# A change to a kernel

A Trainium2 kernel in raw Bass. Each change is traced through the code before it is run; then its result is given, and at the end why.

## The inputs

From the reference program:

~~~python
D_MODEL = 1024
BATCH = 1
SEQ = 256
DEPTH = 2
CHUNK = 64
EPS = 1e-6
ROPE_BASE = 10000.0
RET_HEADS = 4
RET_DIM = 128
RET_VDIM = 128
ATT_HEADS = 8
ATT_DIM = 64
ATT_LEFT_CHUNKS = 8
REL_CLIP = 128
REL_SIZE = CHUNK - 1 + REL_CLIP + 1
SB_HEADS = 16
SB_DIM = 64
SB_BLOCK = 128
N_EXPERTS = 16
N_GROUPS = 4
TOP_K = 2
D_EXPERT = 512
N_EVEN = (DEPTH + 1) // 2
N_ODD = DEPTH // 2
RET_W = RET_HEADS * RET_DIM
RET_VW = RET_HEADS * RET_VDIM
ATT_W = ATT_HEADS * ATT_DIM
EVEN_IN = 2 * RET_W + 2 * RET_VW + 3 * ATT_W
EVEN_MIX = RET_VW + ATT_W
EVEN_SPLITS = (RET_W, 2 * RET_W, 2 * RET_W + RET_VW, 2 * RET_W + 2 * RET_VW,
               2 * RET_W + 2 * RET_VW + ATT_W, 2 * RET_W + 2 * RET_VW + 2 * ATT_W)
SB_W = SB_HEADS * SB_DIM
ODD_IN = 3 * SB_W
HEAD_DIM = 64
N_A_LAYERS = DEPTH // 2
N_B_LAYERS = DEPTH - N_A_LAYERS
MEM_LEN = 256
MEM_HEADS = 4
MEM_W = MEM_HEADS * HEAD_DIM
RWKV_HEADS = (D_MODEL - MEM_W) // HEAD_DIM
RWKV_W = RWKV_HEADS * HEAD_DIM
BLOCK = 128
def setup_inputs(seed=0):
    out = dict(first_inputs(seed))
    for name, value in second_inputs(seed + 1).items():
        if name != "x":
            out[name + "_2"] = value
    return out
def setup_inputs(seed=0):
    import zlib
    import numpy as np
    out = dict(_drawn_inputs(seed))
    spreads = {}
    factors = {'att_q_norm_g': 8.0,
     'att_k_norm_g': 3.64,
     'ffn_pre_norm_2': 4.765,
     'mix_norm_2': 3.517,
     'ffn_post_norm_2': 5.769,
     'mem_norm_2': 8.0,
     'mem_q_norm_2': 8.0,
     'mem_k_norm_2': 8.0,
     'a_w_up_2': 5.368,
     'a_a0_2': 3.176,
     'a_kk_scale_2': 64.0,
     'a_k_a_2': 6.016,
     'a_lnx_g_2': 52.633,
     'a_lnx_b_2': 64.0,
     'b_q_norm_2': 8.0,
     'kv_norm_2': 22.355,
     'kv_k_norm_2': 21.697,
     'rel_bias_2': 17.36}
    for name, (base, spread) in spreads.items():
        noise = np.random.default_rng([zlib.crc32(name.encode()), seed]).standard_normal(out[name].shape)
        drawn = base * np.exp(spread * noise) if base else spread * noise
        out[name] = __import__('jax').numpy.asarray(drawn.astype(out[name].dtype))
    for name, factor in factors.items():
        out[name] = (out[name] * factor).astype(out[name].dtype)
    return out
~~~

## The kernel

This version passes the check below. Parts that the changes do not touch are left out, as marked.

~~~python
from contextlib import ExitStack
import math
import numpy as np
import concourse.bass as bass
from concourse import mybir
F32 = mybir.dt.float32
F32R = mybir.dt.float32r
BF16 = mybir.dt.bfloat16
U32 = mybir.dt.uint32
ALU = mybir.AluOpType
ACT = mybir.ActivationFunctionType
AX = mybir.AxisListType
P = 128
T = 256
NT = T // P
D = 1024
KD = D // P
EPS = 1e-6
LNX_EPS = 64e-5
NEG = -1e30
RAW = 3
PIECE = 2048
CHUNK = 64
EVEN_W = 3584
ODD_W = 3072
A_W = 2816
SHIFT_TILES = 20
NE = 16
DFF = 2816
HC = 256
MOE_CHUNKS = NE * 512 // HC
FFN_CHUNKS = DFF // HC
ADA_W = 6 * D
ADA_HALF = ADA_W // 2
# ... lines 35 to 40 stand in the diff
    i = np.arange(P)
    c = {}
    same = (i[:, None] // CHUNK) == (i[None, :] // CHUNK)
    jj, tt = i[:, None], i[None, :]
    lower = np.array([[float(j < e) for j in range(4)] for e in range(4)]).reshape(1, 16)
    keep = np.concatenate([
        np.eye(P), np.ones((P, P)), np.where(jj >= tt, -1.0, 0.0), -np.ones((P, P)),
        (jj <= tt) & same, same, (i < 64)[:, None], (i >= 64)[:, None], np.repeat(lower, P, 0)], 1).astype(f)
    lv = [((jj >> (l + 1)) == (tt >> (l + 1))) & (((jj >> l) & 1) == 0) & (((tt >> l) & 1) == 1)
          for l in range(6)]
    rw_masks = np.concatenate(lv[1:] + [lv[0], lv[0].T, (jj < tt) & same], 1).astype(f)
    tok = np.arange(T)
    dec = []
    for h in range(4):
        lg = np.log(1.0 - 2.0 ** (-5.0 - h))
        m = np.exp(lg * np.abs(tok[None, :] - tok[:, None])) * (128.0 ** -0.5)
        m = m * ((tok[:, None] // CHUNK) <= (tok[None, :] // CHUNK))
        dec.append(np.concatenate([m[:P], m[P:, P:]], 1))
    inv = (10000.0 ** (-np.arange(0, 128, 2, dtype=np.float32) / np.float32(128))).astype(f)
    ang = (tok.astype(f)[:, None] * inv[None, :]).astype(f)
    rope = np.concatenate([np.cos(ang).reshape(2, P, 64).transpose(1, 0, 2).reshape(P, 128),
                           np.sin(ang).reshape(2, P, 64).transpose(1, 0, 2).reshape(P, 128)], 1)
    am = np.where((tok[None, :] // CHUNK) <= (tok[:, None] // CHUNK), 0.0, NEG)
    even = np.concatenate([np.concatenate(dec, 1), rope, am[:P, :P][::-1], am[P:][::-1]], 1).astype(f)
# ... lines 65 to 83 left out
class Plan:
# ... lines 85 to 94 left out
    def add(self, kind, what, free):
# ... lines 96 to 104 left out
    def ada(self, row, third):
        self.ada_order.append((len(self.pieces), row, third))
        self.add("ada", ADA_PER_ROW * row + third, ("ada_used", len(self.ada_order)))
    def gemm(self, name, width, cols=256, between=()):
        g = dict(base=self.gemm_chunks, n=-(-width // 512), width=width, pieces=[], cols=cols, split=self.split)
        between = list(between)
        for o in range(0, width, cols):
            self.split += 1
            g["pieces"].append(len(self.pieces))
            self.add("gemm", (name, o), ("w_lo", self.split))
# ... lines 115 to 122 left out
    def swiglu(self, name, n):
# ... lines 124 to 130 left out
        for kind, c in order:
            self.split += 1
            self.add(kind, (name, c), ("w_lo", self.split))
        self.swi_chunks += n
def plan():
    p = Plan()
    for row in range(KD):
        p.ada(row, 0)
    p.gemm("even_in", EVEN_W, between=[(row, third) for row in range(KD) for third in (1, 2)])
# ... lines 140 to 160 left out
SPLITS = {"n_even": 4, "even_mix": 4, "n_moe0": 4, "n_odd": 4, "odd_mix": 4, "n_moe1": 4, "n_pre0": 4, "n_mem0": 4,
# ... lines 162 to 164 left out
SPLIT_OF = {"even_in": "n_even", "even_out": "even_mix", "odd_in": "n_odd", "odd_out": "odd_mix", "mem0": "n_mem0",
            "a_in": "n_mix0", "a_out": "a_mix", "kv": "n_kv", "mem1": "n_mem1", "b_q": "n_mix1", "b_out": "b_mix"}
HT, XN, PROJ, ROWS, WORK = 0, 2048, 4096, 11264, 15360
POOL = 24576
NORMS = ["n_even", "n_moe0", "n_odd", "n_moe1", "n_pre0", "n_mem0", "n_mix0", "n_post0", "n_kv", "n_pre1",
         "n_mem1", "n_mix1", "n_post1"]
JOB_BASE = {"att": 0, "mem0": 16, "mem1": 24, "dil": 32}
def build(nc, a, out):
    ctx = ExitStack()
    with ctx:
# ... lines 175 to 177 left out
        def sem(name):
            if name not in sems:
                sems[name] = ctx.enter_context(nc.semaphore(name))
            return sems[name]
        scratch_bias = nc.dram_tensor("bias_rows", [20, 512], F32, kind="Internal").ap()
# ... lines 183 to 185 left out
        h_hi = sb("h_hi", [P, KD, T], F32R)
        h_lo = sb("h_lo", [P, KD, T], F32R)
# ... lines 188 to 192 left out
        gcols = sb("gcols", [P, 13, KD])
        rcols = sb("rcols", [P, 50])
        omu = sb("omu", [P, SHIFT_TILES])
        mcols = sb("mcols", [P, 2, 4, KD])
        mgain = sb("mgain", [P, 4, KD])
        cact = sb("cact", [P, KD])
# ... lines 199 to 201 left out
        router_w = sb("router_w", [P, KD, NE])
        router_b = sb("router_b", [P, NE])
        psum = ctx.enter_context(nc.psum_tensor("psum", [P, 8, 512], F32))
        def bank(b, n=1):
            return psum[:, b, :] if n == 1 else psum[:, b:b + n, :].rearrange("p b n -> p (b n)")
        def view(off, *dims):
            n = int(np.prod(dims))
            v = pool[:, off:off + n]
            if len(dims) == 2:
                return v.rearrange("p (a b) -> p a b", a=dims[0])
            if len(dims) == 3:
                return v.rearrange("p (a b c) -> p a b c", a=dims[0], b=dims[1])
            return v
        off = 0
        K = {}
        for nm, w in (("ident", 128), ("ones", 128), ("neg_from", 128), ("neg_ones", 128), ("chunk_incl", 128),
                      ("head_ones", 128), ("head_cols", 2), ("lower", 16)):
# ... lines 219 to 221 left out
        hT = view(HT, KD, T)
# ... lines 223 to 247 left out
        NGAIN = {"n_even": mgain[:, 0, :], "n_moe0": mgain[:, 1, :], "n_odd": mgain[:, 2, :],
# ... lines 249 to 252 left out
        NSHIFT = {"n_even": mcols[:, 0, 0, :], "n_moe0": mcols[:, 0, 2, :], "n_odd": mcols[:, 1, 0, :],
                  "n_moe1": mcols[:, 1, 2, :]}
        XSEEN = {"n_even": 0, "n_moe0": 1, "n_odd": 2, "n_moe1": 3, "n_pre0": 4, "n_mem0": 0, "n_mix0": 5,
                 "n_post0": 6, "n_kv": 7, "n_pre1": 7, "n_mem1": 0, "n_mix1": 8, "n_post1": 9}
        proj_e = view(PROJ, NT, EVEN_W)
        decay_t = view(WORK, 4, 384)
        rope_c = view(WORK + 1536, NT, 64)
        rope_s = view(WORK + 1664, NT, 64)
        att_ban = view(WORK + 1792, 384)
        qk_t = view(WORK + 2176, 8, T)
        ret_s = view(WORK + 4224, 2, 384)
        att_p = view(WORK + 4992, 2, 768)
        att_pt = view(WORK + 6528, 768)
        anti = view(WORK + 7296, P)
        rot_a = view(WORK + 4992, 2, 512)
        rot_b = view(WORK + 6016, 2, 512)
# ... lines 269 to 271 left out
        qf = view(PROJ, KD, T)
        kf = view(PROJ + 2048, KD, T)
        v_o = view(PROJ + 4096, NT, D)
        SBW = WORK
# ... lines 276 to 280 left out
        comb_b = view(WORK, NE, T)
        hid = [view(WORK + 4096, 2, HC), view(WORK + 4608, 2, HC)]
        comb_t = view(WORK + 5120, T)[0:NE, :]
        ada1 = view(WORK + 6144, ADA_HALF)
        rt = view(WORK + 5376, 512)
# ... lines 286 to 288 left out
        mem_kv = view(WORK, NT, 512)
# ... lines 290 to 292 left out
        W = [view(WORK + 1536 * i, 6, T) for i in range(6)]
        Wf = [view(WORK + 1536 * i, 1536) for i in range(6)]
        Fr, Fk, Fv = F[:, 0:6, :], F[:, 6:12, :], F[:, 12:18, :]
        rw_reset = view(XN, T)
        v_tok, b_tok, k_tok = (view(WORK + 1536 * i, NT, 768) for i in range(3))
        TT = view(ROWS, 6, 4, P)
        U = view(WORK + 6144, NT, 768)
# ... lines 300 to 314 left out
        kd = view(WORK, NT, 768)
        q_d = view(PROJ + 3072, NT, D)
        qd_t = view(PROJ + 5120, 8, T)
        def bias_dil(g, h, t):
            o = WORK + 384 * (4 * g + h)
# ... lines 320 to 389 left out
        def _(sp):
# ... lines 391 to 403 left out
            def static_piece(n):
# ... lines 405 to 409 left out
                if kind == "ada":
                    src = a["ada_w"][0].rearrange("(p t) n -> p (t n)", t=KD)
# ... lines 412 to 427 left out
                else:
# ... lines 429 to 431 left out
                    load(n, src, 2 if kind == "down" else KD)
            ada_1 = a["ada_w"][1].rearrange("(p t) (h n) -> p t h n", t=KD, h=2)
            def ada_half(t, h, before):
                src = ada_1[:, t, h, :]
                sp.wait_ge(sem("ada_used"), ADA_PIECES + before)
                sp.dma_start(ada1, src).then_inc(sem("ada1_landed"), 16)
            def moe(name):
# ... lines 439 to 446 left out
                with sp.Fori(0, loops - 1) as i:
                    for q in range(4):
                        r = 2 + 3 * q
                        for j, (kind, e, half) in enumerate((("gate", 2 * i + 2 + (q + 1) // 2, (q + 1) % 2),
# ... lines 451 to 454 left out
                            load(first + r + j, src, 2 if kind == "down" else KD)
# ... lines 456 to 481 left out
        def _(pl):
            pl.dma_start(cact[:, :], a["c"].rearrange("a (p t) -> p (a t)", t=KD)).then_inc(sem("c_in"), 16)
            pl.dma_start(x[:, :, :], a["x"].rearrange("a (t p) d -> p (a t) d", p=P)).then_inc(sem("x_in"), 16)
            pl.dma_start(keep[:, :], a["c_keep"]).then_inc(sem("keep_in"), 16)
            pl.dma_start(gcols[:, :, :], a["gain_cols"].rearrange("p (n k) -> p n k", k=KD)).then_inc(sem("cols_in"), 16)
# ... lines 487 to 498 left out
            hot = view(WORK + 2176, 4, 512)
            pl.dma_start(hot[:, 0:2, :], a["c_hot_rel"].rearrange("(k p) n -> p k n", p=P)).then_inc(sem("hot_in"), 16)
            pl.dma_start(hot[0:32, 2, :], a["c_hot_t5"]).then_inc(sem("hot_in"), 16)
            pl.dma_start(hot[0:12, 3, :], a["c_ban"]).then_inc(sem("hot_in"), 16)
            pl.dma_start(view(WORK + 4224, 2, 8), a["rel_t"].rearrange("(k p) n -> p k n", p=P)).then_inc(sem("hot_in"), 16)
            pl.dma_start(view(WORK + 4240, 12)[0:32, :], a["rel_bias_2"]).then_inc(sem("hot_in"), 16)
            pl.dma_start(view(WORK, 2176), a["c_even"]).then_inc(sem("even_in"), 16)
            pl.wait_ge(sem("bias_rows"), 2)
            pl.dma_start(scratch_bias[0:8, :], view(WORK + 4256, 512)[0:8, :]).then_inc(sem("bias_out"), 16)
            pl.dma_start(scratch_bias[8:20, :], view(WORK + 4768, 512)[0:12, :]).then_inc(sem("bias_out"), 16)
# ... lines 509 to 521 left out
            for h in range(8):
                for t in range(NT):
                    b_ = bias_att(h, t)
                    pl.tensor_tensor(b_, b_, att_ban[:, 0:P] if t == 0 else att_ban[:, P:384], ALU.add)\
# ... lines 526 to 532 left out
            pl.wait_ge(sem("norm_T"), 4 * (NORMS.index("n_mix0") + 1))
# ... lines 534 to 572 left out
        for nm, bl in TRS.items():
# ... lines 574 to 579 left out
        def _(pe):
            def transposes(nm, *ready):
                for r in ready:
                    pe.wait_ge(sem(r[0]), r[1])
                for i, (srcs, _) in enumerate(TRS[nm]):
                    B = TR_BASE[nm] + i
                    e = B - 4
                    if e >= 0:
                        pe.wait_ge(sem("tr_act" if e % 2 == 0 else "tr_dve"), e // 2 + 1)
                    for k, src in enumerate(srcs):
                        m = pe.transpose(bank(4 + B % 4)[:, P * k:P * k + P], src, ident)
                    m.then_inc(sem("tr_done"), 1)
            def transposed(nm):
                na, nd = tr_counts(nm)
                if na > 0:
                    pe.wait_ge(sem("tr_act"), na)
                if nd > 0:
                    pe.wait_ge(sem("tr_dve"), nd)
            def norm(nm):
                n = NORMS.index(nm)
                pe.wait_ge(sem("norm_xn"), 2 * (n + 1))
                for b in range(4):
                    for k in range(2):
                        for t in range(NT):
                            j = 2 * b + k
# ... lines 605 to 610 stand in the diff
                g = PL.gemms[nm]
                split = SPLIT_OF[nm]
                pe.wait_ge(sem("h_split_lo"), SPLIT_BASE[split] + SPLITS[split])
                for c in range(g["n"]):
                    G = g["base"] + c
                    kind = gemm_dst(nm, c)[0]
                    if G >= 4:
                        for e in EVAC[G - 4]:
                            pe.wait_ge(sem(e[0]), e[1])
                    pair, cols = 2 * (G % 4), g["cols"]
                    ks = PIECE // cols
                    for o in range(512 * c, min(512 * c + 512, g["width"]), cols):
                        n = g["split"] + o // cols
                        pe.wait_ge(sem("w_lo"), n + 1)
                        wh, wl = (w[:, n % 3, :].rearrange("p (k n) -> p k n", k=ks) for w in (w_hi, w_lo))
                        lo = o - 512 * c
                        for f in range(2):
                            fs = slice(P * f, P * f + P)
                            dst = bank(pair + lo // 256)[:, T * f:T * f + T] if kind in ("feat", "shift") else \
                                bank(pair + f)[:, lo:lo + cols]
                            for k in range(ks):
                                for q, (wt, ht) in enumerate(((wh, h_hi), (wh, h_lo), (wl, h_hi))):
                                    lhs, rhs = (wt[:, k, fs], ht[:, k, :]) if kind in ("feat", "shift") else \
                                        (ht[:, k, fs], wt[:, k, :])
                                    m = pe.matmul(dst, lhs, rhs, start=k == 0 and q == 0, stop=k == ks - 1 and q == 2)
                        m.then_inc(sem("w_used"), 1)
            def swiglu(nm):
                s = PL.swi[nm]
                G0, U0 = s["base"], s["split"]
                def zero_products(start):
                    for b in range(4):
                        m = pe.matmul(bank(b), zbf[:, :], spread, start=start, stop=not start, skip_group_check=True)
                    if not start:
                        m.then_inc(sem("sums_done"), 1)
                def gate_up(c, q, n, j, r):
                    pe.wait_ge(sem("w_lo"), U0 + n + 1)
                    pe.wait_ge(sem("silu_done" if j == 0 else "hid_ready"), max(G0 + c, 1) if isinstance(c, int) else G0 + c)
                    wh, wl = (w[:, (U0 + r) % 3, :].rearrange("p (k n) -> p k n", k=KD) for w in (w_hi, w_lo))
                    for f in range(2):
                        for k in range(KD):
# ... lines 651 to 653 left out
                            m = pe.matmul(o, wl[:, k, fs], h_hi[:, k, :], start=False, stop=k == KD - 1)
                    m.then_inc(sem("w_used"), 1)
                def down(c, q, n, r):
# ... lines 657 to 660 left out
                    for f in range(2):
                        for t in range(NT):
                            ts = slice(P * t, P * t + P)
                            for h in range(2):
                                o, hs = bank(2 * t + h), slice(512 * h, 512 * h + 512)
                                for lhs, rhs in ((hh, wh), (hh, wl), (hl, wh)):
                                    m = pe.matmul(o, lhs[:, f, ts], rhs[:, f, hs], start=False, stop=False,
                                                  skip_group_check=True)
# ... lines 669 to 685 left out
                last = s["n"] - 1
                down(last, last % 4, 3 * last + 2, 2)
# ... lines 688 to 723 left out
                                m = pe.transpose(bank(4, 2)[:, P * k:P * k + P],
                                                 att_p[:, (j - 1) % 2, o:o + P], ident)
                                k += 1
                        m.then_inc(sem("att_pt"), 1)
            def modulation(layer, columns, rows):
                def sums(col, n):
                    third, o = col // PIECE, col % PIECE
                    return acc_0[third][:, o:o + n] if layer == 0 else acc[:, col:col + n]
                for j in columns:
                    for k in range(KD):
                        m = pe.matmul(bank(4)[:, KD * j + k:KD * j + k + 1], sums(D * (0, 1, 3, 4)[j] + P * k, P),
                                      K["ones"][:, 0:1], start=True, stop=True)
                m.then_inc(sem("mod_cols"), 1)
                for j in rows:
                    for h in range(2):
                        m = pe.matmul(bank(2 * j + h), K["ones"], sums(D * (2, 5)[j] + 512 * h, 512),
                                      start=True, stop=True)
                if rows:
                    m.then_inc(sem("mod_rows"), 1)
            pe.wait_ge(sem("keep_in"), 16)
            pe.wait_ge(sem("hot_in"), 80)
            hot = view(WORK + 2176, 4, 512)
            for k in range(2):
                m = pe.matmul(bank(6)[0:8, :], view(WORK + 4224, 2, 8)[:, k, :], hot[:, k, :], start=k == 0, stop=k == 1)
# ... lines 748 to 755 stand in the diff
            pe.wait_ge(sem("ada_used"), ADA_PIECES)
            for e in moved("even_in", 6) + moved("even_in", 5) + moved("even_in", 4) + moved("even_in", 3):
                pe.wait_ge(sem(e[0]), e[1])
            modulation(0, (2, 3), (0, 1))
            pe.wait_ge(sem("rotated"), 1)
            pe.wait_ge(sem("mod_moved"), 2)
            pe.wait_ge(sem("mod_rows_in"), 2)
            transposes("ret_qk")
            transposed("ret_qk")
            for h in range(5):
                if h < 4:
                    if h > 1:
                        pe.wait_ge(sem("ret_decayed"), h - 1)
                    o = bank(h % 2)
                    pe.matmul(o[:, 0:T], qk_t[:, 4 + h, 0:P], qk_t[:, h, :], start=True, stop=True)
                    pe.matmul(o[:, T:T + P], qk_t[:, 4 + h, P:T], qk_t[:, h, P:T], start=True, stop=True)\
                      .then_inc(sem("ret_scores"), 1)
                if h >= 1:
                    g = h - 1
                    pe.wait_ge(sem("ret_decayed"), g + 1)
                    if g > 1:
                        pe.wait_ge(sem("ret_moved"), g - 1)
                    o = bank(2 + g % 2)
                    v = proj_e[:, :, D + P * g:D + P * g + P]
# ... lines 780 to 790 left out
            def router(layer):
                pe.wait_ge(sem("x_new"), 1 + 2 * layer)
                for t in range(NT):
                    for k in range(KD):
                        m = pe.matmul(bank(4)[:, NE * t:NE * t + NE], hT[:, k, P * t:P * t + P], router_w[:, k, :],
                                      start=k == 0, stop=k == KD - 1)
# ... lines 797 to 803 left out
                    m = pe.matmul(bank(e // 2)[:, T * (e % 2):T * (e % 2) + T],
                                  bc(ident[0:NE, e:e + 1], [NE, P]), comb_t, start=True, stop=True)
                    if e % 2:
                        m.then_inc(sem("comb_ps"), 1)
                pe.wait_ge(sem("comb_act"), 4 * (layer + 1))
                pe.wait_ge(sem("comb_dve"), 4 * (layer + 1))
            norm("n_moe0")
            router(0)
            swiglu("moe0")
            pe.wait_ge(sem("ada_used"), ADA_PIECES + ADA_HALVES)
            pe.wait_ge(sem("x_new"), 2)
            modulation(1, (0, 1, 2, 3), (0, 1))
            norm("n_odd")
            gemm("odd_in")
            for e in moved("odd_in", 5):
                pe.wait_ge(sem(e[0]), e[1])
            for s_ in range(18):
                if s_ < 16:
                    h = s_
                    half = slice(64 * (h % 2), 64 * (h % 2) + 64)
                    kk, qq = kf[half, h // 2, :], qf[half, h // 2, :]
                    if h > 1:
                        pe.wait_ge(sem("sb_soft"), h - 1)
                    if h > 1:
# ... lines 828 to 836 stand in the diff
                        if not last:
                            m.then_inc(sem("sb_z"), 1)
                if 1 <= s_ <= 16:
                    h = s_ - 1
                    pe.wait_ge(sem("sb_masked"), h + 1)
                    o, sp_ = bank(2 + h % 2), sb_sp[h % 2]
                    pe.matmul(o[:, 0:P], K["neg_from"], sp_[:, 0:P], start=False, stop=False, skip_group_check=True)
                    pe.matmul(o[:, P:T], K["neg_from"], sp_[:, P:T], start=False, stop=False, skip_group_check=True)
                    pe.matmul(o[:, P:T], K["neg_ones"], sp_[:, T:T + P], start=False, stop=False,
                              skip_group_check=True)
                    pe.matmul(o[:, T:T + P], K["neg_from"], sp_[:, T:T + P], start=False, stop=True,
                              skip_group_check=True).then_inc(sem("sb_sums"), 1)
                if s_ >= 2:
                    h = s_ - 2
                    pe.wait_ge(sem("sb_weights"), h + 1)
                    if h > 1:
                        pe.wait_ge(sem("sb_out"), h - 1)
                    o, av = bank(4 + h % 2), sb_a[h % 2]
                    v = v_o[:, :, 64 * h:64 * h + 64]
                    pe.matmul(o[:, 0:64], av[:, 0:P], v[:, 0, :], start=True, stop=True)
                    pe.matmul(o[:, 64:128], av[:, P:T], v[:, 0, :], start=True, stop=False)
                    pe.matmul(o[:, 64:128], av[:, T:T + P], v[:, 1, :], start=False, stop=True)\
                      .then_inc(sem("sb_pv"), 1)
            transposes("odd_mix", ("sb_out", 16))
# ... lines 861 to 1027 left out
            transposed("b_mix")
            gemm("b_out")
            norm("n_post1")
            swiglu("post1")
        @block.scalar
        def _(act):
            done = [0]
            def step(ins):
                done[0] += 1
                ins.then_inc(sem("act_step"), 1)
                act.wait_ge(sem("act_step"), done[0])
            def norm(nm):
                n = NORMS.index(nm)
                if nm == "n_even":
                    act.wait_ge(sem("x_in"), 16)
                elif nm == "n_mem0":
                    act.wait_ge(sem("mem_in"), 16)
                elif nm == "n_mem1":
                    act.wait_ge(sem("mem_in"), 32)
                if XSEEN[nm] > 0:
                    act.wait_ge(sem("x_new"), XSEEN[nm])
                if 2 * n > 0:
                    act.wait_ge(sem("norm_xn"), 2 * n)
                for t in range(NT):
                    act.activation(xn[:, t, :], NSRC[nm][:, t, :], ACT.Square, accum_out=ss[:, t:t + 1])\
# ... lines 1053 to 1058 stand in the diff
                    shift = NSHIFT[nm][:, j:j + 1] if nm in NSHIFT else 0.0
                    act.activation(hT[:, j, :], bank(b)[:, T * (j % 2):T * (j % 2) + T], ACT.Identity, bias=shift,
                                   scale=NGAIN[nm][:, j:j + 1]).then_inc(sem("norm_act"), 1)
            def gemm(nm):
                g = PL.gemms[nm]
                count = len(g["pieces"])
                for k in range(1, min(3, count)):
                    split_piece(nm, k, k)
                for c in range(g["n"]):
                    G = g["base"] + c
                    kind, dst = gemm_dst(nm, c)
                    if 2 * c + 3 < count:
                        split_piece(nm, 2 * c + 3, 2 * c + 3)
                    if not kind.startswith("resid"):
                        act.wait_ge(sem("w_used"), PL.done_at[G])
                    ps = bank(2 * (G % 4))
                    if kind == "copy":
                        d = dst[:, 0, :]
                        act.activation(d, ps[:, 0:d.shape[1]], ACT.Copy).then_inc(sem("ev_act"), 1)
                    elif kind == "feat":
                        act.activation(flat(dst[:, 0:2, :]), ps, ACT.Copy,
                                       scale=0.125 if c < 2 else 1.0).then_inc(sem("ev_act"), 1)
                    elif kind == "kv":
                        for lo, hi, d, o in KV_PARTS[c]:
                            m = act.activation(d[:, 0, o:o + hi - lo], ps[:, lo:hi], ACT.Copy)
# ... lines 1084 to 1147 left out
                    J = base + j
                    if j < len(jobs):
                        segs = job(*jobs[j])[0]
                        n = segs[0]["n"]
                        act.wait_ge(sem("att_logits"), J + 1)
                        if J > 1:
                            act.wait_ge(sem("att_pt"), J - 1)
                        src = bank(2 * (j % 2), 2).rearrange("p (s n) -> p s n", n=T)[:, 0:len(segs), 0:n]
                        dst = att_p[:, j % 2, :].rearrange("p (s n) -> p s n", n=T)[:, 0:len(segs), 0:n]
                        act.activation(dst, src, ACT.Exp, bias=nmax[:, j % 2:j % 2 + 1],
                                       accum_out=esum[:, j % 4:j % 4 + 1]).then_inc(sem("att_exp"), 1)
                    if j >= 1:
                        J1 = J - 1
                        nb = sum(len(sg["v"]) for sg in job(*jobs[j - 1])[0])
                        act.wait_ge(sem("att_pt"), J1 + 1)
                        if J1 > 0:
                            act.wait_ge(sem("att_pv"), J1)
                        act.activation(att_pt[:, 0:P * nb], bank(4, 2)[:, 0:P * nb], ACT.Copy)\
                           .then_inc(sem("att_pts"), 1)
            act.wait_ge(sem("cols_in"), 80)
            act.wait_ge(sem("keep_in"), 16)
            act.wait_ge(sem("c_in"), 16)
            act.activation(csilu[:, :], cact[:, :], ACT.Silu).then_inc(sem("silu_done"), 1)
            def modulation(layer):
# ... lines 1172 to 1179 stand in the diff
            act.wait_ge(sem("ev_dve"), 7)
            act.activation(proj_e[:, :, 1536:2048], proj_e[:, :, 1536:2048], ACT.Silu).then_inc(sem("even_gate"), 1)
            modulation(0)
            transposes("ret_qk")
            for h in range(4):
                act.wait_ge(sem("ret_pv"), h + 1)
                act.activation(xn[:, :, P * h:P * h + P], bank(2 + h % 2)[:, 0:T].rearrange("p (t n) -> p t n", t=NT),
                               ACT.Copy).then_inc(sem("ret_moved"), 1)
            heads(0)
            heads(1)
            transposes("att_qk")
            attention("att")
            split_piece("even_out", 0, 0)
            transposes("even_mix")
            split_h("even_mix")
            gemm("even_out")
            def router(layer):
                act.wait_ge(sem("router_ps"), layer + 1)
                act.activation(rt_sc, bank(4)[:, 0:2 * NE], ACT.Sigmoid).then_inc(sem("router_sig"), 1)
                for b in range(0, 8, 2):
                    act.wait_ge(sem("comb_ps"), 8 * layer + b + 1)
                    act.activation(flat(comb_b[:, 2 * b:2 * b + 2, :]), bank(b), ACT.Copy).then_inc(sem("comb_act"), 1)
            split_piece("moe0", 0, 0)
            norm("n_moe0")
# ... lines 1204 to 1207 left out
            modulation(1)
# ... lines 1209 to 1332 left out
            transposes("dil_q")
            attention("mem1")
            attention("dil")
            split_piece("b_out", 0, 0)
            transposes("b_mix")
            split_h("b_mix")
            gemm("b_out")
            split_piece("post1", 0, 0)
            norm("n_post1")
            split_h("n_post1")
            swiglu("post1")
        @block.vector
        def _(dve):
            done = [0]
            def step(ins):
                done[0] += 1
                ins.then_inc(sem("dve_step"), 1)
                dve.wait_ge(sem("dve_step"), done[0])
            def norm(nm):
                n = NORMS.index(nm)
                dve.wait_ge(sem("norm_ss"), 2 * (n + 1))
                step(dve.tensor_scalar(var, ss, 1.0 / D, EPS, ALU.mult, ALU.add))
                dve.reciprocal(var, var).then_inc(sem("norm_var"), 1)
                dve.wait_ge(sem("norm_rstd"), n + 1)
# ... lines 1357 to 1362 stand in the diff
                    if nm in NSHIFT:
                        m = dve.tensor_scalar(hT[:, j, :], bank(b)[:, T * (j % 2):T * (j % 2) + T], NGAIN[nm][:, j:j + 1],
                                              NSHIFT[nm][:, j:j + 1], ALU.mult, ALU.add)
                    else:
                        m = dve.tensor_scalar(hT[:, j, :], bank(b)[:, T * (j % 2):T * (j % 2) + T], NGAIN[nm][:, j:j + 1], None, ALU.mult)
                    m.then_inc(sem("norm_dve"), 1)
            def gemm(nm):
                g = PL.gemms[nm]
                count = len(g["pieces"])
                for k in range(1, min(3, count)):
                    split_piece(nm, k, k)
                for c in range(g["n"]):
                    G = g["base"] + c
                    kind, dst = gemm_dst(nm, c)
                    if 2 * c + 3 < count:
                        split_piece(nm, 2 * c + 3, 2 * c + 3)
                    dve.wait_ge(sem("w_used"), PL.done_at[G])
                    pair = 2 * (G % 4)
                    ps = bank(pair + 1)
                    if kind == "copy":
                        d = dst[:, 1, :]
                        dve.tensor_copy(d, ps[:, 0:d.shape[1]]).then_inc(sem("ev_dve"), 1)
                    elif kind == "feat":
                        dve.tensor_scalar(flat(dst[:, 2:4, :]), ps, 0.125 if c < 2 else 1.0, None, ALU.mult)\
# ... lines 1387 to 1391 left out
                    elif kind == "shift":
                        for f in range(4):
                            n = 4 * c + f
                            dve.wait_ge(sem("shift_mu"), n - n % 2 + 2)
                            m = dve.scalar_tensor_tensor(
                                out=F[:, n, :], in0=bank(pair + f // 2)[:, T * (f % 2):T * (f % 2) + T],
                                scalar=omu[:, n:n + 1], in1=sh_tmp[n % 4][:, 0:T], op0=ALU.mult, op1=ALU.add)
                            m.then_inc(sem("shift_mixed"), 1)
                    else:
                        cols = slice(512 * c, 512 * c + 512)
                        both = psum[:, pair:pair + 2, :]
                        if kind == "resid_g":
                            row = grow[dst[0]][0][:, cols].unsqueeze(1)
                            step(dve.tensor_tensor(xn[:, :, cols], both, bc(row, [P, NT, 512]), ALU.mult))
                            m = dve.tensor_tensor(x[:, :, cols], x[:, :, cols], xn[:, :, cols], ALU.add)
                        else:
                            m = dve.tensor_tensor(x[:, :, cols], x[:, :, cols], both, ALU.add)
# ... lines 1409 to 1420 left out
            def heads(n, parts, width, gains, scale=1.0):
                col = 0
                for v in parts:
                    H = v.shape[1]
                    sq = pool[:, XN:XN + H * width].rearrange("p (h d) -> p h d", h=H) if n > 1 else \
                        pool[:, WORK + 4992:WORK + 4992 + H * width].rearrange("p (h d) -> p h d", h=H)
                    step(dve.tensor_tensor(sq, v, v, ALU.mult))
                    m = dve.tensor_reduce(hss[:, col:col + H], sq, AX.X, ALU.add)
# ... lines 1429 to 1432 left out
                step(dve.tensor_scalar(hvar, hss, 1.0 / width, EPS, ALU.mult, ALU.add))
# ... lines 1434 to 1467 left out
            def split_piece(nm, r, n):
# ... lines 1469 to 1473 left out
                if nm == "even_in":
                    ada_piece(KD + n)
# ... lines 1476 to 1485 left out
            def swiglu(nm):
# ... lines 1487 to 1505 left out
                def ada_part(i, q):
                    dve.wait_ge(sem("ada1_landed"), 32 * i + 16 * q + 16)
                    half = acc[:, q * ADA_HALF:(q + 1) * ADA_HALF]
                    dve.scalar_tensor_tensor(out=half, in0=ada1, scalar=csilu[:, bass.ds(i, 1)], in1=half,
                                             op0=ALU.mult, op1=ALU.add).then_inc(sem("ada_used"), 1)
# ... lines 1511 to 1536 left out
                    ada_part(loops, 1)
                dve.wait_ge(sem("sums_done"), s["no"] + 1)
                for t in range(NT):
                    ps = bank(2 * t, 2)
                    if moe:
                        step(dve.tensor_tensor(xn[:, t, :], ps, grow[int(nm[-1])][1], ALU.mult))
                        m = dve.tensor_tensor(x[:, t, :], x[:, t, :], xn[:, t, :], ALU.add)
                    else:
                        m = dve.scalar_tensor_tensor(out=x[:, t, :], in0=ps, scalar=0.5, in1=x[:, t, :],
                                                     op0=ALU.mult, op1=ALU.add)
                    m.then_inc(sem("x_new" if t else "x_part"), 1)
            def mod_cols(layer, halves, n):
                dve.wait_ge(sem("mod_cols"), n)
                for j in halves:
                    m = dve.tensor_copy(mcols[:, layer, 2 * j:2 * j + 2].rearrange("p j k -> p (j k)"),
                                        bank(4)[:, 2 * KD * j:2 * KD * j + 2 * KD])
                step(m)
                for j in halves:
                    m = dve.scalar_tensor_tensor(out=mgain[:, 2 * layer + j, :], in0=mcols[:, layer, 1 + 2 * j, :],
                                                 scalar=1.0, in1=gcols[:, layer + 2 * j, :], op0=ALU.add, op1=ALU.mult)
                m.then_inc(sem("mod_moved"), 1)
            def ada_piece(n):
                no, row, third = PL.ada_order[n]
                dve.wait_ge(sem(f"landed{PL.pieces[no]['slot']}"), PL.pieces[no]["landed"])
                if row > 0:
# ... lines 1562 to 1582 stand in the diff
                ada_piece(n)
            dve.wait_ge(sem("ev_act"), 7)
            dve.wait_ge(sem("ev_dve"), 7)
            dve.wait_ge(sem("even_in"), 16)
            dve.wait_ge(sem("bias_out"), 32)
            for t in range(NT):
                v = proj_e[:, t, 0:1024].rearrange("p (h d) -> p h d", h=8)
                x1, x2 = v[:, :, 0:64], v[:, :, 64:128]
                co = bc(rope_c[:, t, :].unsqueeze(1), [P, 8, 64])
                si = bc(rope_s[:, t, :].unsqueeze(1), [P, 8, 64])
                r = [z.rearrange("p (h d) -> p h d", h=8) for z in (rot_a[:, 0, :], rot_a[:, 1, :],
                                                                    rot_b[:, 0, :], rot_b[:, 1, :])]
                dve.tensor_tensor(r[0], x1, co, ALU.mult)
                dve.tensor_tensor(r[1], x2, si, ALU.mult)
                dve.tensor_tensor(r[2], x1, si, ALU.mult)
                step(dve.tensor_tensor(r[3], x2, co, ALU.mult))
                dve.tensor_tensor(x1, r[0], r[1], ALU.subtract)
                step(dve.tensor_tensor(x2, r[2], r[3], ALU.add))
            dve.memset(tiny[:, 160:161], 0.0).then_inc(sem("rotated"), 1)
            mod_cols(0, (1,), 2)
            transposes("ret_qk")
            for h in range(4):
                dve.wait_ge(sem("ret_scores"), h + 1)
                if h > 1:
# ... lines 1607 to 1609 left out
            dve.wait_ge(sem("norm_T"), 4)
# ... lines 1611 to 1625 left out
            def router(layer):
# ... lines 1627 to 1630 left out
                step(dve.tensor_tensor(sel.rearrange("p (t e) -> p t e", t=NT), rt_sc.rearrange("p (t e) -> p t e", t=NT),
                                       bc(router_b[:, :].unsqueeze(1), [P, NT, NE]), ALU.add))
                def ranks(v, groups, out_):
# ... lines 1634 to 1644 left out
                    step(dve.tensor_tensor(cmp_[:, 0:n], cmp_[:, 0:n], eq[:, 0:n], ALU.add))
                    step(dve.tensor_reduce(out_, cmp_[:, 0:n].rearrange("p (g j) -> p g j", j=4), AX.X, ALU.add))
# ... lines 1647 to 1649 left out
                step(dve.tensor_reduce(gs, sel.rearrange("p (g e) -> p g e", e=4), AX.X, ALU.add))
# ... lines 1651 to 1655 left out
                step(dve.tensor_reduce(tot, pick.rearrange("p (t e) -> p t e", t=NT), AX.X, ALU.add))
# ... lines 1657 to 1670 left out
            mod_cols(1, (0, 1), 3)
# ... lines 1672 to 1677 left out
            for s_ in range(18):
                if s_ < 16:
# ... lines 1680 to 1683 left out
                    dve.scalar_tensor_tensor(out=sb_sp[h % 2], in0=bank(h % 2)[:, 0:384], scalar=0.0, in1=sb_abs[h % 2],
                                             op0=ALU.max, op1=ALU.add).then_inc(sem("sb_soft"), 1)
# ... lines 1686 to 1724 left out
                dve.wait_ge(sem("norm_T"), 4 * (NORMS.index(f"n_mem{q}") + 1))
# ... lines 1726 to 1742 left out
            dve.wait_ge(sem("norm_T"), 4 * (NORMS.index("n_mix0") + 1))
# ... lines 1744 to 1753 left out
            for i in range(6):
                m = dve.tensor_tensor_scan(W[2][:, i, :], rw_reset, W[0][:, i, :], 0.0, ALU.mult, ALU.add)
# ... lines 1756 to 1762 left out
            for i in range(6):
                m = dve.tensor_scalar(W[4][:, i, :], W[1][:, i, :], -1.0, rcols[:, 38 + i:39 + i], ALU.add, ALU.mult)
            step(m)
            step(dve.scalar_tensor_tensor(out=flat(Fk), in0=Wf[4], scalar=1.0, in1=flat(Fk), op0=ALU.add, op1=ALU.mult))
# ... lines 1767 to 1832 left out
            for c in range(4):
# ... lines 1834 to 1837 left out
                dve.tensor_tensor(Z, bank(0, 2)[:, 0:768], U[:, t, :], ALU.add).then_inc(sem("rw_z"), 1)
# ... lines 1839 to 1843 left out
                for e in range(2):
# ... lines 1845 to 1847 left out
                    m = dve.tensor_tensor(st, st, new, ALU.add)
# ... lines 1849 to 1855 left out
            for i in range(7):
# ... lines 1857 to 1865 left out
                if i >= 1:
# ... lines 1867 to 1869 left out
                    for e in range(2):
                        o = P * (i - 1) + 64 * e
                        m = dve.tensor_tensor(y_r[:, :, o:o + 64], y_r[:, :, o:o + 64], src[:, e, :, 64 * e:64 * e + 64],
                                              ALU.add)
# ... lines 1874 to 1877 left out
            for t in range(NT):
                m = dve.tensor_reduce(hss[:, 12 * t:12 * t + 12], ys[t], AX.X, ALU.add)
# ... lines 1880 to 1887 left out
            for t in range(NT):
                m = dve.tensor_reduce(hss[:, 12 * t:12 * t + 12], ys[t], AX.X, ALU.add)
            step(m)
            step(dve.tensor_scalar(hvar[:, 0:24], hss[:, 0:24], 1.0 / 64, LNX_EPS, ALU.mult, ALU.add))
# ... lines 1892 to 1896 left out
            for o, op in ((1536, ALU.mult), (2304, ALU.add)):
# ... lines 1898 to 1904 left out
            step(dve.tensor_tensor(y_r, y_r, yc, ALU.add))
# ... lines 1906 to 1923 left out
            dve.wait_ge(sem("norm_T"), 4 * (NORMS.index("n_kv") + 1))
# ... lines 1925 to 1942 left out
            dve.wait_ge(sem("norm_T"), 4 * (NORMS.index("n_mix1") + 1))
# ... lines 1944 to 1988 left out
~~~

## The check

Each version is built for the chip and then run in the instruction-level simulator with its race detector on. The run must end, and the outputs must be finite and agree with the reference within bounds. A version can fail by a data race, a semaphore race, a deadlock, NaN or inf, wrong values, a read of memory that it has not written, or a refusal by the build. The simulator fills memory that was never written with NaN and refuses most reads of bytes that still belong to an earlier tile.

## Change 1, to the kernel above

~~~diff
--- before.py
+++ after.py
@@ -35,6 +35,7 @@
 ADA_PIECES = KD * ADA_W // PIECE
 ADA_PER_ROW = ADA_W // PIECE
 ADA_HALVES = 2 * KD
+EARLY = 3
 DECAY = math.exp(-0.5)
 def constants():
     f = np.float32
@@ -605,6 +606,9 @@
                             m = pe.transpose(bank(b)[:, T * k + P * t:T * k + P * t + P],
                                              xn[:, t, P * j:P * j + P], ident)
                     m.then_inc(sem("norm_T"), 1)
+                if nm == "n_even":
+                    pe.wait_ge(sem("ada_used"), KD)
+                    modulation(0, (0, 1), ())
                 pe.wait_ge(sem("norm_act"), 4 * (n + 1))
                 pe.wait_ge(sem("norm_dve"), 4 * (n + 1))
             def gemm(nm):
@@ -748,8 +752,6 @@
             m.then_inc(sem("bias_ps"), 1)
             pe.matmul(bank(7)[0:12, :], view(WORK + 4240, 12)[0:32, :], hot[0:32, 2, :], start=True, stop=True)\
               .then_inc(sem("bias_ps"), 1)
-            pe.wait_ge(sem("ada_used"), KD)
-            modulation(0, (0, 1), ())
             norm("n_even")
             pe.wait_ge(sem("mod_moved"), 1)
             gemm("even_in")
@@ -828,9 +830,7 @@
                         pe.wait_ge(sem("sb_exp"), h - 1)
                     for bk in (h % 2, 2 + h % 2):
                         last = bk >= 2
-                        pe.matmul(bank(bk)[:, 0:P], kk[:, 0:P], qq[:, 0:P], start=True, stop=not last,
-                                  skip_group_check=True)
-                        pe.matmul(bank(bk)[:, P:T], kk[:, 0:P], qq[:, P:T], start=not last, stop=not last,
+                        pe.matmul(bank(bk)[:, 0:T], kk[:, 0:P], qq[:, 0:T], start=True, stop=not last,
                                   skip_group_check=True)
                         m = pe.matmul(bank(bk)[:, T:T + P], kk[:, P:T], qq[:, P:T], start=not last, stop=not last,
                                       skip_group_check=True)
@@ -1053,6 +1053,8 @@
                        .then_inc(sem("norm_ss"), 1)
                 act.wait_ge(sem("norm_var"), n + 1)
                 act.activation(rstd, var, ACT.Sqrt).then_inc(sem("norm_rstd"), 1)
+                if nm == "n_even":
+                    act.wait_ge(sem("mod_moved"), 1)
                 for j in (0, 1, 4, 5):
                     b = j // 2
                     act.wait_ge(sem("norm_T"), 4 * n + b + 1)
@@ -1172,8 +1174,8 @@
                 act.wait_ge(sem("mod_rows"), layer + 1)
                 for j in range(2):
                     act.activation(grow[layer][j], bank(2 * j, 2), ACT.Copy).then_inc(sem("mod_rows_in"), 1)
+            norm("n_even")
             split_piece("even_in", 0, 0)
-            norm("n_even")
             split_h("n_even")
             gemm("even_in")
             act.wait_ge(sem("ev_act"), 7)
@@ -1357,6 +1359,9 @@
                 for t in range(NT):
                     dve.tensor_scalar(xn[:, t, :], NSRC[nm][:, t, :], rstd[:, t:t + 1], None, ALU.mult)\
                        .then_inc(sem("norm_xn"), 1)
+                if nm == "n_even":
+                    shift_and_scale()
+                    dve.wait_ge(sem("mod_moved"), 1)
                 for j in (2, 3, 6, 7):
                     b = j // 2
                     dve.wait_ge(sem("norm_T"), 4 * n + b + 1)
@@ -1562,21 +1567,24 @@
                     dve.wait_ge(sem("ada_used"), n if third == 0 else n - 1)
                 dve.scalar_tensor_tensor(out=acc_0[third], in0=piece(no), scalar=csilu[:, row:row + 1], in1=acc_0[third],
                                          op0=ALU.mult, op1=ALU.add).then_inc(sem("ada_used"), 1)
-            dve.wait_ge(sem("bias_ps"), 2)
-            dve.wait_ge(sem("hot_in"), 80)
-            dve.tensor_copy(view(WORK + 4256, 512)[0:8, :], bank(6)[0:8, :]).then_inc(sem("bias_rows"), 1)
-            dve.tensor_tensor(view(WORK + 4768, 512)[0:12, :], bank(7)[0:12, :], view(WORK + 2176, 4, 512)[0:12, 3, :],
-                              ALU.add).then_inc(sem("bias_rows"), 1)
             dve.wait_ge(sem("cols_in"), 80)
             dve.tensor_scalar(omu[:, :], rcols[:, 0:SHIFT_TILES], -1.0, 1.0, ALU.mult, ALU.add).then_inc(sem("hid_ready"), 1)
             dve.wait_ge(sem("silu_done"), 1)
             dve.wait_ge(sem("ada_b_in"), 48)
-            for n in range(KD):
+            for n in range(EARLY):
                 ada_piece(n)
-            mod_cols(0, (0,), 1)
+            def shift_and_scale():
+                for n in range(EARLY, KD):
+                    ada_piece(n)
+                dve.wait_ge(sem("bias_ps"), 2)
+                dve.wait_ge(sem("hot_in"), 80)
+                dve.tensor_copy(view(WORK + 4256, 512)[0:8, :], bank(6)[0:8, :]).then_inc(sem("bias_rows"), 1)
+                dve.tensor_tensor(view(WORK + 4768, 512)[0:12, :], bank(7)[0:12, :], view(WORK + 2176, 4, 512)[0:12, 3, :],
+                                  ALU.add).then_inc(sem("bias_rows"), 1)
+                mod_cols(0, (0,), 1)
             dve.wait_ge(sem("keep_in"), 16)
+            norm("n_even")
             split_piece("even_in", 0, 0)
-            norm("n_even")
             split_h("n_even")
             gemm("even_in")
             for n in range(KD + 14, ADA_PIECES):
~~~

### Trace

1. Hunks in order.
 - `EARLY = 3`: a new constant.
 - PE `norm`: for `n_even`, after the transposes, `ada_used` >= 8 and `modulation(0, (0, 1), ())` into bank 4.
 - PE: the same two lines leave the place before `norm("n_even")`.
 - PE `odd_in` attention: two score matmuls become one over `0:T` in banks 0 to 3.
 - ACT `norm`: a `mod_moved` wait before `hT` is written.
 - ACT: `norm("n_even")` moves before `split_piece("even_in", 0, 0)`.
 - DVE `norm`: `shift_and_scale()` and a `mod_moved` wait after the `xn` writes.
 - DVE: three ada pieces first; five pieces, bias rows and `mod_cols` go into `shift_and_scale`; norm precedes the split.

2. Do the new names exist when called? PE `norm` names `modulation`, defined in the same function before `norm("n_even")` is called. DVE `norm` names `shift_and_scale`, defined before the call and using the earlier `ada_piece` and `mod_cols`. `EARLY` is at module level. Closed.

3. Can the engines wait in a ring? Tracing from the start:
 - DVE does pieces 0, 1, 2 (`ada_used` = 3), then waits `norm_ss` >= 2.
 - ACT needs `x_in`, squares both halves (`norm_ss` = 2), and waits `norm_var` 1, which DVE gives next. ACT then gives `norm_rstd` and stops at `mod_moved` 1.
 - DVE writes `xn` twice (`norm_xn` = 2), then runs pieces 3 to 7, so `ada_used` = 8.
 - PE, past `hot_in` and both `bias_ps` increments, passes `norm_xn` 2, transposes (`norm_T` = 4), passes `ada_used` 8, and raises `mod_cols` to 1.
 - DVE passes `bias_ps` 2, raises `bias_rows` to 2, passes `mod_cols` 1, and raises `mod_moved` to 1.
 - ACT and DVE then write `hT`, giving PE `norm_act` 4 and `norm_dve` 4.
 PE's transposes do not wait for `mod_moved`, so no ring forms here.

4. Do the loads or Pool hold this up? Three raw slots hold pieces 0 to 2, which DVE consumes before norm. Each later piece n from 3 to 7 follows an earlier slot's `ada_used`, all in DVE's program order. Pool waits `bias_rows` 2 after `x_in`, `keep_in`, `cols_in` and `hot_in` have been issued. Where the `ada_b_in` loads are issued is left out, but DVE's wait for them previously preceded `mod_cols` and now also precedes norm. The printed Pool waits after `bias_rows` feed consumers after `even_in`. No printed dependency closes a cycle.

5. Does swapping split and norm stall anything? Both ACT and DVE swap, so a handshake inside `split_piece` sees the same order on both sides. For `even_in`, DVE's split ends in `ada_piece(KD + n)`; for n = 0 that is piece 8, row 0, third 1. It still follows pieces 0 to 7, which `shift_and_scale` finished, so the order is 0..7, 8 as before. PE first needs `w_lo` in `gemm`, after norm. Closed by the program order.

6. Is piece 3 a same-engine read of an unfinished accumulator? `ada_piece` waits `ada_used` >= 3 for n = 3 and >= 7 for n = 7; the increment sits on each accumulate. The Trainium skill says a VectorE read after write needs a semaphore even on one queue, and that wait is present.

7. Could `acc_0[0]` lie under `xn`, now overwritten before modulation reads it? Its definition is left out. ACT's `Square` into `xn` waited in the old code only for input loads (`cols_in`, `keep_in`, `c_in`, `x_in`) and for whatever the first split required; piece 8 reuses the slot of piece 5, which demands no more than six consumed pieces. An overlap would therefore have been unordered against modulation in the passing version. Under `hT`? The first writes there now follow `mod_moved` 1 on both engines, and that follows PE's `mod_cols` increment. Matmuls complete in program order per the skill, so the reads have ended. Either printed possibility is covered.

8. Are `mgain` and `mcols` ready for the evacuations? `mod_cols(0, (0,), 1)` copies bank 4 columns 0:16, `step`s, computes `mgain[:, 0, :]`, and increments `mod_moved` on that last write. `gcols` is covered by `cols_in` >= 80. ACT's new wait orders its scale and bias reads; DVE's own wait orders its pointer scalars. Formerly ACT got this through `norm_xn` and `norm_T`; that path is gone, and the new wait replaces it.

9. PSUM. Norm transposes use banks 0 to 3, modulation bank 4 columns 0:16, bias banks 6 and 7. While PE writes bank 4, DVE may read 6 and 7: different banks. ACT cannot touch banks 0 to 3 until `mod_moved`. DVE reads bank 4 only after `mod_cols`. Chunk 2 of `gemm` reuses banks 4 and 5, chunk 3 banks 6 and 7; `pe.wait_ge(sem("mod_moved"), 1)` before `gemm` follows the bias reads as well as the bank 4 copy, since DVE's `step` in `mod_cols` and queue order put them earlier, and `norm_dve` comes later still. Banks 0 to 3 are released by `norm_act` and `norm_dve` 4.

10. Bias rows move later: does anything overwrite `hot` first? `hot` spans WORK+2176 to WORK+4224, the rows WORK+4256 to WORK+5280. `c_even` covers WORK to WORK+2176. `qk_t` and `rot_a` writers run after `even_in`, and DVE waits `bias_out` 32 before rotating. `xn`, `hT` and `proj_e` end below WORK. No overlap.

11. Merged score matmul. `kk[:, 0:P]` is a 64 x 128 stationary operand, `qq[:, 0:T]` a 64 x 256 moving one from the same half; output 256 fp32 columns in one bank, under 512. For banks 0 and 1, `start=True, stop=True`, and `T:T+P` also starts; nothing accumulates there.

12. For banks 2 and 3 the merged matmul has `start=True, stop=False`. It clears the whole bank over all four quadrants, since 128 partitions are written, and overwrites columns 0:256. The next, `start=False`, finds columns 256:384 with clear bits and overwrites. The `neg_from` and `neg_ones` matmuls then add on set bits. The first product used to start the bank alone with the second `start=False`; values are identical. `sb_z` still rides the last score matmul of bank 0/1, so its count is 1 per head. All carry `skip_group_check`.

13. Semaphore counts: `mod_cols` is still raised in the order 1, 2, 3 by PE, with `mod_cols(0, (1,), 2)` after `rotated`. `mod_moved`, `ada_used` and `bias_rows` are raised by DVE alone in order. A new waiter at 1 on ACT is a lower bound on a rising count, so no ambiguous meeting of increments appears.

14. Weighing: no fault found. The riskiest access is ACT's read of `NGAIN`/`NSHIFT`, whose old ordering through `norm_T` disappeared; `act.wait_ge(sem("mod_moved"), 1)` closes it. What remains is the unseen placement of `acc_0`, argued safe in step 7. The forecast is a pass.

Verdict before the run: it passes the check (chance of passing: 89 in 100).

### Result

The version passed the check.

## Why change 1 passed

A near version failed with a data race:

~~~text
RaceCondition: Single-core race (core 0)
READ(mgain) without proper synchronization with prior op WRITE(mgain) which is DVE instruction #17, but this READ is only synchronized with DVE instructions through #16.
Prior Instruction I-14380 : DVE TensorScalarPtr wait:S[dve_step]>=2 out=[dt.float32@mgain_set:[[32, 128], [1, 8]]] in=[dt.float32@mcols_set+8:[[64, 128], [1, 8]], 1, dt.float32@gcols_set:[[104, 128], [1, 8]]] op0=AluOpType.add reverse0=False op1=AluOpType.mult reverse1=False apply_transpose=False is_tensor_scalar_addr=False is_scalar_tensor_tensor=True is_tensor_tensor_scan=False negate_second_output=False  update:S[mod_moved]++1
[cut]
~~~

From that version to this one:

~~~diff
--- before.py
+++ after.py
@@ -1362,4 +1362,5 @@
                 if nm == "n_even":
                     shift_and_scale()
+                    dve.wait_ge(sem("mod_moved"), 1)
                 for j in (2, 3, 6, 7):
                     b = j // 2
~~~

The riskiest place is VectorE's read of `mgain` in `norm("n_even")`. The change moves `mod_cols(0, (0,), 1)` into `shift_and_scale()`, after the `xn` writes, so its last instruction, which writes `mgain[:, 0, :]` and increments `mod_moved`, is closely followed by VectorE's own `hT` evacuations, which read `NGAIN[nm][:, j:j + 1]`.

The waits on `norm_T` do not cover that write: PE's transposes need only `norm_xn`, now raised earlier. `step(m)` inside `mod_cols` covers the `mcols` copy, not the `mgain` write after it.

The near version lacked VectorE's `dve.wait_ge(sem("mod_moved"), 1)`. Its message names instruction #17, the `mgain` write updating `mod_moved`, as unsynchronised, with coverage through #16. Counting the printed instructions gives the same numbers: `omu` is 1, the copy behind `dve_step` 2 is 16, the `mgain` write 17. The reader is cut off, but is likely VectorE's first `hT` `tensor_scalar`, because the only differing line is VectorE's wait.

The deciding rule is the Trainium skill's VectorE page: a same-engine read after write needs a semaphore, shown there for a per-partition scalar operand. The message agrees. ScalarE's own reads are ordered by `act.wait_ge(sem("mod_moved"), 1)`.

The trace in hindsight. The forecast was right. Step 8 decided it: "DVE's own wait orders its pointer scalars" names the line the near version lacked. The closing step instead ranked ScalarE's read as riskiest; both reads needed their waits, and the near run exposes the one on VectorE.

One clause of step 4 is wrong: VectorE's `ada_b_in` wait preceded the norm in the old code too. What is new is that it precedes the `bias_rows` increments, on which Pool waits. Step 7 rested on the left-out definition of `acc_0` and on an argument from the earlier version; step 5 on a partly left-out `split_piece`; step 4 on left-out Pool and load lines. The pass shows that no race or stall was reported from these in the simulator; it settles nothing about the chip.

To carry over. When a computed per-partition scale is moved to just before its use on the same VectorE queue, check for a semaphore wait on the scale's last write, not on an earlier step of its computation.
